# A change to a kernel

A Trainium2 kernel in Tile. Each change is traced through the code before it is run; then its result is given, and at the end why.

## The inputs

From the reference program:

~~~python
D_MODEL = 1024
BATCH = 1
SEQ = 2048
DEPTH = 2
N_MIXERS = 2
N_LAYERS_A = (DEPTH + 1) // 2
N_LAYERS_B = DEPTH // 2
MIX_WIDTH = D_MODEL
CONV_WIDTH = 3
CONV_GROUPS = 8
POOL_WINDOWS = (2, 4, 8, 16)
N_POOL_GROUPS = len(POOL_WINDOWS)
POOL_GROUP_DIM = MIX_WIDTH // N_POOL_GROUPS
PLE_DIM = 256
EPS = 1e-6
kernel_name = "hybrid_shortconv_pool_ple_trunk"
_drawn_inputs = setup_inputs
def setup_inputs(seed: int = 0) -> dict:
    key = jax.random.key(seed)
    ks = jax.random.split(key, 16)
    f32 = jnp.float32
    E, D, G = MIX_WIDTH, D_MODEL, POOL_GROUP_DIM
    nrm = lambda k, shape, fan_in: jax.random.normal(k, shape, f32) * (fan_in ** -0.5)
    gain = lambda k, shape: 1.0 + 0.02 * jax.random.normal(k, shape, f32)
    return {
        "x": jax.random.normal(ks[0], (BATCH, SEQ, D), f32),
        "p": jax.random.normal(ks[1], (DEPTH, BATCH, SEQ, PLE_DIM), f32),
        "norm_mix": gain(ks[2], (DEPTH, D)),
        "a_w_in": nrm(ks[3], (N_LAYERS_A, D, 4 * E), D),
        "a_w_conv": nrm(ks[4], (N_LAYERS_A, CONV_WIDTH, E), CONV_WIDTH),
        "a_w_out": nrm(ks[5], (N_LAYERS_A, E, D), E),
        "b_w_in": nrm(ks[6], (N_LAYERS_B, D, 2 * E), D),
        "b_w_grp": nrm(ks[7], (N_LAYERS_B, N_POOL_GROUPS, G, G), G),
        "b_scale": gain(ks[8], (N_LAYERS_B, E)),
        "b_w_out": nrm(ks[9], (N_LAYERS_B, E, D), E),
        "ple_norm": gain(ks[10], (DEPTH, D)),
        "ple_w_gate": nrm(ks[11], (DEPTH, D, D), D),
        "ple_w_proj": nrm(ks[12], (DEPTH, PLE_DIM, D), PLE_DIM),
        "final_norm": gain(ks[13], (D,)),
    }
def setup_inputs(seed=0):
    import zlib
    import numpy as np
    out = dict(_drawn_inputs(seed))
    spreads = {}
    factors = {'b_scale': 25.352, 'ple_norm': 29.417, 'final_norm': 7.523}
    for name, (base, spread) in spreads.items():
        noise = np.random.default_rng([zlib.crc32(name.encode()), seed]).standard_normal(out[name].shape)
        drawn = base * np.exp(spread * noise) if base else spread * noise
        out[name] = __import__('jax').numpy.asarray(drawn.astype(out[name].dtype))
    for name, factor in factors.items():
        out[name] = (out[name] * factor).astype(out[name].dtype)
    return out
~~~

## The kernel

This version passes the check below.

~~~python
from contextlib import ExitStack
import concourse.bass as bass
import concourse.tile as tile
from concourse import mybir
from concourse._compat import with_exitstack
from concourse.bass_utils import run_bass_kernel_spmd as _run
from concourse.masks import make_identity
F32 = mybir.dt.float32
BF16 = mybir.dt.bfloat16
F32R = mybir.dt.float32r
AF = mybir.ActivationFunctionType
ALU = mybir.AluOpType
P = 128
D = 1024
S = 2048
T = 512
KT = D // P
NCH = S // T
PLE = 256
EPS = 1e-6
WINDOWS = (2, 4, 8, 16)
HALO = 15
G_MIX, G_PLE, G_FIN, C_CONV, C_SCALE, C_INV = 0, 16, 32, 40, 64, 72
NPAR = C_INV + HALO
W_AIN = 0
W_AOUT = 32
W_GATE = (40, 50)
W_BZ = 60
W_BOUT = 68
W_UT = 76
W_GRP = 84
EVENS = (0, 2, 4, 6, 1, 3, 5, 7)
B_ORDER = tuple(range(KT - 1, -1, -1))
LOOK = 3
NWARM = 10
HK = D // 2
FOLDS = 3
LAG = 3
@with_exitstack
def trunk_kernel(ctx: ExitStack, tc: tile.TileContext, xT, xN, pT, wts, par, out):
    nc = tc.nc
    const = ctx.enter_context(tc.tile_pool(name="const", bufs=1))
    wring = ctx.enter_context(tc.tile_pool(name="wring", bufs=4))
    rawp = ctx.enter_context(tc.tile_pool(name="rawp", bufs=4))
    acts = ctx.enter_context(tc.tile_pool(name="acts", bufs=31))
    nx = ctx.enter_context(tc.tile_pool(name="nx", bufs=4))
    wk = ctx.enter_context(tc.tile_pool(name="wk", bufs=10))
    st = ctx.enter_context(tc.tile_pool(name="st", bufs=2))
    rbp = ctx.enter_context(tc.tile_pool(name="rbp", bufs=4))
    accp = ctx.enter_context(tc.tile_pool(name="accp", bufs=2))
    pm = ctx.enter_context(tc.tile_pool(name="pm", bufs=7, space=bass.MemoryType.PSUM))
    pst = ctx.enter_context(tc.tile_pool(name="pst", bufs=1, space=bass.MemoryType.PSUM))
    dram = ctx.enter_context(tc.tile_pool(name="dram", bufs=1, space=bass.MemoryType.DRAM))
    def wtile():
        return wk.tile([P, 528], F32, tag="wk", name="wk")
    par_sb = const.tile([P, NPAR], F32, name="par_sb")
    nc.sync.dma_start(out=par_sb, in_=par)
    def pcol(c):
        return par_sb[:, c:c + 1]
    ident2 = const.tile([P, 2, P], F32, name="ident2")
    for b in range(2):
        make_identity(nc, ident2[:, b, :])
    fold8 = const.tile([P, 8, 64], F32, name="fold8")
    for b in range(8):
        nc.gpsimd.tensor_tensor(out=fold8[:, b, :], in0=ident2[:, 0, 0:64], in1=ident2[:, 1, 64:128], op=ALU.add)
    ones_f = const.tile([P, 1], F32, name="ones_f")
    nc.vector.memset(ones_f, 1.0)
    ones_s = const.tile([P, P], F32, name="ones_s")
    nc.vector.memset(ones_s, 1.0)
    ones_r = const.tile([P, P], F32R, name="ones_r")
    nc.vector.tensor_copy(out=ones_r, in_=ones_s)
    nhalf = const.tile([P, 8], F32, name="nhalf")
    nc.vector.memset(nhalf, -0.5)
    uh = const.tile([P, KT, 2], F32, name="uh")
    nc.vector.memset(uh, 0.0)
    qh = const.tile([P, KT, HALO], F32, name="qh")
    nc.vector.memset(qh, 0.0)
    wcomb = [dram.tile([P, KT, P], F32, name=f"wcomb{j}", tag=f"wcomb{j}") for j in range(KT)]
    n_dram = [dram.tile([P, 7, T], F32, name=f"ndr{kk}", tag=f"ndr{kk}") for kk in range(4)]
    p_dram = {(i, ch): dram.tile([P, KT, T], F32, name=f"pdr{i}{ch}", tag=f"pdr{i}{ch}")
              for i in range(2) for ch in range(NCH - i)}
    h_dram = [dram.tile([P, KT, T], F32, name=f"hdr{ch}", tag=f"hdr{ch}") for ch in range(NCH)]
    s_dram = {("a", i): dram.tile([P, 2, D], F32, name=f"sda{i}", tag=f"sda{i}") for i in range(2 * KT)}
    so_dram = [dram.tile([P, 4, KT // 2, HK], F32, name=f"sdo{i}", tag=f"sdo{i}") for i in range(2)]
    y_dram = {(m, kk): dram.tile([P, 7, T], F32, name=f"ydr{m}{kk}", tag=f"ydr{m}{kk}")
              for m in range(4) for kk in range(4)}
    newest = [None]
    def load_raw(raw, src, parts=1):
        n = D // parts
        for i in range(parts):
            newest[0] = nc.sync.dma_start(out=raw[:, i * n:(i + 1) * n], in_=src[:, i * n:(i + 1) * n])
    def split_raw(raw, hi, lo, parts=1, eng=nc.vector, n=D):
        n = n // parts
        for i in range(parts):
            c = slice(i * n, (i + 1) * n)
            nc.scalar.copy(out=hi[:, c], in_=raw[:, c])
            eng.tensor_tensor(out=lo[:, c], in0=raw[:, c], in1=hi[:, c].bitcast(F32), op=ALU.subtract)
        return hi, lo
    def wpair(pool, tag):
        w = pool.tile([P, 2, D], F32R, tag=tag, name="w")
        return w[:, 0, :], w[:, 1, :]
    sums = {}
    def load_pair(i):
        for src in (wts[i], wts[i + 1]):
            raw = rawp.tile([P, D], F32, tag="raw", name="raw")
            load_raw(raw, src)
            yield raw
    def sums12(raw1, raw2):
        s12 = rawp.tile([P, D], F32, tag="raw", name="s12")
        nc.vector.tensor_tensor(out=s12[:, :HK], in0=raw2[:, :HK], in1=raw2[:, HK:], op=ALU.add)
        nc.vector.tensor_tensor(out=s12[:, HK:], in0=s12[:, :HK], in1=raw1[:, :HK], op=ALU.subtract)
        return s12
    def sums34(raw1, raw2, s12):
        nc.vector.tensor_tensor(out=raw1[:, :HK], in0=raw1[:, :HK], in1=raw2[:, :HK], op=ALU.subtract)
        nc.vector.tensor_tensor(out=raw1[:, HK:], in0=raw1[:, HK:], in1=s12[:, HK:], op=ALU.subtract)
        return raw1
    def prepare_sums(layer, i):
        base = (W_AOUT, W_BOUT)[layer] + 2 * i
        with tc.issue_after(newest[0].ins):
            w11, w12, w21, w22 = (fetch(wts[base + r][:, c * HK:(c + 1) * HK]) for r in range(2) for c in range(2))
        vec(w22, w21, w22, ALU.add)
        vec(w21, w11, w21, ALU.subtract)
        vec(w11, w22, w11, ALU.subtract)
        vec(w12, w12, w11, ALU.subtract)
        for n, sm in enumerate((w22, w11, w21, w12)):
            nc.sync.dma_start(out=so_dram[layer][:, n, i, :], in_=sm)
    def out_granule(layer, name, i):
        raw = rawp.tile([P, 2, HK], F32, tag="raw", name="raw")
        sel, off = {"x11": (0, 0), "x21": (0, HK), "t4": (1, HK)}.get(name, (None, 0))
        if sel is None:
            src = so_dram[layer][:, ("t1", "t2", "t3", "x22").index(name), 2 * i:2 * i + 2, :]
            nc.sync.dma_start(out=raw, in_=src)
        else:
            base = (W_AOUT, W_BOUT)[layer] + 4 * i + sel
            for c in range(2):
                nc.sync.dma_start(out=raw[:, c, :], in_=wts[base + 2 * c][:, off:off + HK])
        return split_raw(raw.rearrange("p a e -> p (a e)"), *wpair(wring, "w"))
    def first_sums(i, part):
        apart = i < 2
        if part == 0 and apart:
            raw = rawp.tile([P, D], F32, tag="raw", name="raw")
            load_raw(raw, wts[W_AIN + 2 * i])
            return split_raw(raw, *wpair(wring, "w"))
        if part == (1 if apart else 0):
            sums[i] = list(load_pair(W_AIN + 2 * i))
        raws = sums[i]
        if part == 0:
            return split_raw(raws[0], *wpair(wring, "w"))
        if part == 1:
            raws.append(sums12(*raws))
            nc.sync.dma_start(out=s_dram["a", i][:, 0, :], in_=raws[2])
            return split_raw(raws[2], *wpair(wring, "w"))
        if part == 2:
            sums34(*raws)
            nc.sync.dma_start(out=s_dram["a", i][:, 1, :], in_=raws[0])
            return split_raw(raws[0], *wpair(wring, "w"))
        hi, lo = wpair(wring, "w")
        return split_raw(raws[1][:, HK:], hi[:, :HK], lo[:, :HK], n=HK)
    def later_sums(i, part):
        raw = rawp.tile([P, D], F32, tag="raw", name="raw")
        n = HK if part == 3 else D
        nc.sync.dma_start(out=raw[:, :n], in_=(wts[W_AIN + 2 * i], s_dram["a", i][:, 0, :], s_dram["a", i][:, 1, :],
                                               wts[W_AIN + 2 * i + 1][:, HK:])[part])
        hi, lo = wpair(wring, "w")
        return split_raw(raw[:, :n], hi[:, :n], lo[:, :n], n=n)
    def load_granule(key):
        kind, idx = key
        if kind == "sum":
            sc, i, part = idx
            return later_sums(i, part) if sc else first_sums(i, part)
        if kind == "o":
            return out_granule(*idx)
        raw = rawp.tile([P, D], F32, tag="raw", name="raw")
        if kind == "comb":
            load_raw(raw, wcomb[idx].rearrange("p k e -> p (k e)"))
        else:
            load_raw(raw, pT[idx] if kind in ("p", "q") else wts[idx])
        if kind in ("p", "pt"):
            hi, lo = (new_act().rearrange("p a t -> p (a t)") for _ in range(2))
        else:
            hi, lo = wpair(wring, "w")
        return split_raw(raw, hi, lo)
    order = []
    def ple_order(layer, ch, p, w):
        return [(p, layer * NCH + ch)] + [(w, W_GATE[layer] + 8 + h) for h in range(2)]
    def filler_order(layer, ch):
        return ple_order(layer, ch, "q", "w")
    def fold_order(g):
        return [("w", W_GRP + g // 2), ("w", W_UT + 2 * g), ("w", W_UT + 2 * g + 1)]
    def sum_order(sc, n):
        r = [(0, 0), (1, 0)] + [(i, part) for i in range(2) for part in (1, 2, 3)]
        r += [(i, part) for i in range(2, n) for part in range(4)]
        return [("sum", (sc, i, part)) for i, part in r]
    OUT_NAMES = ("x11", "t2", "t1", "x22", "t3", "x21", "t4")
    def out_order(layer):
        return [("o", (layer, name, i)) for name in OUT_NAMES for i in range(2)]
    order += ple_order(0, 0, "p", "pt") + [("p", 1)]
    for sc in range(2):
        order += filler_order(0, 2) if sc else []
        order += sum_order(sc, 4)
        for i in range(4, 2 * KT, 2):
            order += fold_order(i // 2 - FOLDS) if sc == 0 and FOLDS <= i // 2 < FOLDS + 4 else []
            order += [("sum", (sc, i + r, part)) for r in range(2) for part in range(4)]
        order += filler_order(0, 3) if sc else filler_order(1, 0)
        order += out_order(0)
        order += [("w", W_GATE[0] + i) for t in range(2) for i in range(KT)]
        order += filler_order(1, 1 + sc)
        order += [g for j in B_ORDER for g in (("comb", j), ("w", W_BZ + j))]
        order += out_order(1)
        order += [("w", W_GATE[1] + i) for t in range(2 - sc) for i in range(KT)]
    order += [("p", 2 * NCH - 1)]
    for h in range(2):
        order += [("pt", W_GATE[1] + 8 + h)] + [("w", W_GATE[1] + 4 * h + i) for i in range(4)]
    loaded = []
    pos = [0]
    look = [LOOK]
    def prefetch(upto):
        while len(loaded) < len(order) and len(loaded) <= upto:
            loaded.append(load_granule(order[len(loaded)]))
    def next_granule(key):
        prefetch(pos[0] + look[0])
        assert order[pos[0]] == key, (order[pos[0]], key)
        w = loaded[pos[0]]
        pos[0] += 1
        return w
    def mm(ps, w, col, act, first, last, skip=False):
        wh, wl = w[0][:, col:col + P], w[1][:, col:col + P]
        ah, al = act
        nc.tensor.matmul(out=ps, lhsT=wh, rhs=ah, start=first, stop=False, skip_group_check=skip)
        nc.tensor.matmul(out=ps, lhsT=wh, rhs=al, start=False, stop=False, skip_group_check=skip)
        nc.tensor.matmul(out=ps, lhsT=wl, rhs=ah, start=False, stop=last, skip_group_check=skip)
    hooks = []
    def nop(*_):
        pass
    def psum():
        return pm.tile([P, T], F32, tag="mm", name="mm")
    def dense_w(w, a, c0=0, c1=T, ps=None):
        ps = psum() if ps is None else ps
        for k in range(KT):
            mm(ps, w, k * P, (a[k][:, 0, c0:c1], a[k][:, 1, c0:c1]), k == 0, k == KT - 1)
        if hooks:
            hooks.pop(0)()
        return ps
    def dense(key, a):
        return dense_w(next_granule(key), a)
    def new_act():
        return acts.tile([P, 2, T], F32R, tag="act", name="act")
    def split_act(y):
        a = new_act()
        nc.scalar.copy(out=a[:, 0, :], in_=y)
        nc.vector.tensor_tensor(out=a[:, 1, :], in0=y, in1=a[:, 0, :].bitcast(F32), op=ALU.subtract)
        return a
    def split_scaled(h, gcol):
        a = new_act()
        nc.scalar.activation(out=a[:, 0, :], in_=h, func=AF.Copy, scale=pcol(gcol))
        nc.vector.scalar_tensor_tensor(out=a[:, 1, :], in0=h, scalar=pcol(gcol), in1=a[:, 0, :].bitcast(F32),
                                       op0=ALU.mult, op1=ALU.subtract)
        return a
    class Stat:
        def __init__(self, n=T):
            self.cols = n
            self.nb = n // P
            self.acc = accp.tile([P, T], F32, tag="acc", name="acc")
            self.n = 0
            self.rb = None
        def add(self, h, eng=None, sq_eng=None):
            acc = self.acc[:, :self.cols]
            if self.n == 0:
                nc.scalar.activation(out=acc, in_=h, func=AF.Square)
            else:
                sq = wtile()[:, :self.cols]
                if sq_eng is None:
                    nc.scalar.activation(out=sq, in_=h, func=AF.Square)
                else:
                    sq_eng.tensor_tensor(out=sq, in0=h, in1=h, op=ALU.mult)
                (eng or nc.gpsimd).tensor_tensor(out=acc, in0=acc, in1=sq, op=ALU.add)
            self.n += 1
        def fin1(self):
            hi = st.tile([P, T], F32R, tag="dg", name="acc_hi")
            nc.scalar.copy(out=hi, in_=self.acc)
            lo = st.tile([P, T], F32R, tag="dg", name="acc_lo")
            nc.vector.tensor_tensor(out=lo, in0=self.acc, in1=hi.bitcast(F32), op=ALU.subtract)
            tot = pst.tile([P, 8, 64], F32, tag="st", name="tot")
            for i, part in enumerate((hi, lo)):
                nc.tensor.matmul(out=tot.rearrange("p a b -> p (a b)"), lhsT=ones_r, rhs=part,
                                 start=i == 0, stop=i == 1)
            self.root(tot)
        def root(self, tot):
            own = wtile()[:, :T].rearrange("p (a b) -> p a b", b=64)
            nc.vector.tensor_tensor(out=own, in0=tot, in1=fold8, op=ALU.mult)
            ms = st.tile([P, 8], F32, tag="ms8", name="ms8")
            nc.vector.tensor_reduce(out=ms, in_=own, axis=mybir.AxisListType.X, op=ALU.add)
            nc.vector.tensor_scalar(out=ms, in0=ms, scalar1=1.0 / D, scalar2=EPS, op0=ALU.mult, op1=ALU.add)
            r = st.tile([P, 8], F32, tag="r8", name="r8")
            nc.gpsimd.tensor_tensor(out=r, in0=ms, in1=nhalf, op=ALU.pow)
            rs = st.tile([P, 8], F32R, tag="rs", name="rs")
            nc.vector.tensor_copy(out=rs, in_=r)
            nc.vector.tensor_tensor(out=rs[64:, :], in0=r[64:, :], in1=rs[64:, :].bitcast(F32), op=ALU.subtract)
            self.dg = st.tile([P, 8, 64], F32R, tag="dg", name="dg")
            nc.vector.tensor_tensor(out=self.dg, in0=fold8, in1=rs.bitcast(F32).unsqueeze(2).to_broadcast([P, 8, 64]),
                                    op=ALU.mult)
        def fin2(self):
            bc = pst.tile([P, T], F32, tag="st", name="bc")
            nc.tensor.matmul(out=bc, lhsT=ones_r, rhs=self.dg.rearrange("p a b -> p (a b)"), start=True, stop=True)
            self.rb = rbp.tile([P, T], F32, tag="rb", name="rb")
            nc.scalar.copy(out=self.rb, in_=bc)
        def fin_fast(self):
            nb = self.nb
            tot = pst.tile([P, T], F32, tag="st", name="tot")
            for b in range(nb):
                nc.tensor.matmul(out=tot[:, b:b + 1], lhsT=self.acc[:, b * P:(b + 1) * P], rhs=ones_f,
                                 start=True, stop=True)
            ms = st.tile([P, 4], F32, tag="ms", name="ms")
            nc.vector.tensor_scalar(out=ms[:, :nb], in0=tot[:, 0:nb], scalar1=1.0 / D, scalar2=EPS,
                                    op0=ALU.mult, op1=ALU.add)
            r = st.tile([P, 4], F32, tag="r", name="r")
            nc.gpsimd.tensor_tensor(out=r[:, :nb], in0=ms[:, :nb], in1=nhalf[:, :nb], op=ALU.pow)
            dg = st.tile([P, 4, P], F32, tag="dg", name="dg")
            nc.vector.tensor_tensor(out=dg[:, :nb, :], in0=ident2[:, :nb, :],
                                    in1=r[:, :nb].unsqueeze(2).to_broadcast([P, nb, P]), op=ALU.mult)
            bc = pst.tile([P, T], F32, tag="st", name="bc")
            nc.tensor.matmul(out=bc[:, :self.cols], lhsT=ones_s, rhs=dg[:, :nb, :].rearrange("p a b -> p (a b)"),
                             start=True, stop=True)
            return bc[:, :self.cols]
    def spread(r, c):
        dg = st.tile([P, 4, P], F32, tag="dg", name="dgx")
        for i in range(0, 4, 2):
            nc.vector.tensor_tensor(out=dg[:, i:i + 2, :], in0=ident2,
                                    in1=r[:, c + i:c + i + 2].unsqueeze(2).to_broadcast([P, 2, P]), op=ALU.mult)
        bc = pst.tile([P, T], F32, tag="st", name="bc")
        nc.tensor.matmul(out=bc, lhsT=ones_s, rhs=dg.rearrange("p a b -> p (a b)"), start=True, stop=True)
        rb = rbp.tile([P, T], F32, tag="rb", name="rb")
        nc.scalar.copy(out=rb, in_=bc)
        return rb
    def load_state(src):
        for i in range(0, KT, 2):
            h = acts.tile([P, 2, T], F32, tag="act", name="h")
            nc.sync.dma_start(out=h, in_=src[:, i:i + 2, :])
            yield h
    def tiles(pairs):
        return [h[:, r, :] for h in pairs for r in range(2)]
    def fold(g):
        wg, *u = [next_granule(key) for key in fold_order(g)]
        for half in range(2):
            both = rawp.tile([P, 2, 4, P], F32, tag="raw", name="wc")
            for kk in range(4):
                k = half * 4 + kk
                ps = pm.tile([P, 2, P], F32, tag="mm", name="mm")
                for c in range(2):
                    col = ((g % 2) * 2 + c) * PLE
                    mm(ps.rearrange("p a b -> p (a b)"), u[c], k * P,
                       (wg[0][:, col:col + PLE], wg[1][:, col:col + PLE]), c == 0, c == 1)
                nc.scalar.copy(out=both[:, :, kk, :], in_=ps)
            for i in range(2):
                nc.sync.dma_start(out=wcomb[2 * g + i][:, half * 4:half * 4 + 4, :], in_=both[:, i, :, :])
    def product(ps, w, col, x, first, kks=range(4)):
        for n, kk in enumerate(kks):
            mm(ps, w, col + kk * P, (x[kk][:, 0, :], x[kk][:, 1, :]), first and n == 0, n == 3, skip=not first)
    def copied(ps):
        c = wtile()[:, :T]
        nc.scalar.copy(out=c, in_=ps)
        return c
    def added(ps, c):
        o = wtile()[:, :T]
        nc.vector.tensor_tensor(out=o, in0=ps, in1=c, op=ALU.add)
        return o
    def pair_steps(sc, i, X):
        pa, pb = psum(), psum()
        w = next_granule(("sum", (sc, i, 0)))
        product(pa, w, 0, X("x11"), True)
        product(pb, w, HK, X("x21"), True)
        c1 = copied(pa)
        m1 = added(pb, c1)
        yield
        w = next_granule(("sum", (sc, i, 1)))
        product(pa, w, HK, X("t2"), False)
        c2 = copied(pa)
        pc = psum()
        product(pc, w, 0, X("t1"), True)
        c5 = copied(pc)
        yield
        w = next_granule(("sum", (sc, i, 2)))
        product(pa, w, 0, X("t3"), False)
        n2 = added(pa, c5)
        product(pc, w, HK, X("x22"), False)
        m2 = added(pc, c2)
        w = next_granule(("sum", (sc, i, 3)))
        product(pa, w, 0, X("t4"), False)
        yield m1, m2, pa, n2
    def pair_of(steps):
        for r in steps:
            if r:
                return r
    def mixer_a(sc, X, Y, later):
        def steps(j, i):
            return pair_steps(sc, 2 * j + i, X)
        cv_steps = steps(0, 0)
        due = []
        for j in range(KT):
            zb_steps = steps(j, 1)
            if j == 0:
                next(cv_steps)
                next(zb_steps)
                look[0] = LOOK
                if sc == 0:
                    rb = list(row_stats(0))[-1]
                    rb2 = []
                    for t in range(2):
                        rb2.append(rbp.tile([P, T], F32, tag="rb", name="rb2"))
                        nc.scalar.activation(out=rb2[t], in_=rb[t], func=AF.Square)
            cs1, cs2, v1, v2 = pair_of(cv_steps)
            us = []
            for t, (c, v) in enumerate(((cs1, v1), (cs2, v2))):
                u = wtile()
                if sc == 0:
                    vec(c, c, rb2[t], ALU.mult)
                nc.gpsimd.tensor_copy(out=u[:, 0:2], in_=uh[:, j, :] if t == 0 else us[0][:, T:T + 2])
                nc.vector.tensor_tensor(out=u[:, 2:2 + T], in0=v, in1=c, op=ALU.mult)
                us.append(u)
            if sc == 0:
                nc.gpsimd.tensor_copy(out=uh[:, j, :], in_=us[1][:, T:T + 2])
            if j:
                next(zb_steps)
            next(zb_steps)
            cvs = []
            for u in us:
                cv = wtile()
                nc.scalar.activation(out=cv[:, :T], in_=u[:, 0:T], func=AF.Copy, scale=pcol(C_CONV + j))
                for t in (1, 2):
                    nc.vector.scalar_tensor_tensor(out=cv[:, :T], in0=u[:, t:t + T],
                                                   scalar=pcol(C_CONV + 8 * t + j),
                                                   in1=cv[:, :T], op0=ALU.mult, op1=ALU.add)
                cvs.append(cv)
            for args in due:
                Y.add(*args)
            due = []
            if j == KT - 1:
                Y.begin(later)
            z1, z2, b1, b2 = pair_of(zb_steps)
            if sc == 0 and FOLDS <= j + 1 < FOLDS + 4:
                fold(j + 1 - FOLDS)
            if j + 1 < KT:
                cv_steps = steps(j + 1, 0)
                next(cv_steps)
            for i in () if sc else ((), (0,), (1,), (2,), (3,), (4, 5), (6, 7), ())[j]:
                prepare_sums(*divmod(i, KT // 2))
            for t, (z, b) in enumerate(((z1, b1), (z2, b2))):
                cv = cvs[t][:, :T]
                if sc == 0:
                    vec(z, z, rb[t], ALU.mult)
                    vec(cv, cv, rb[t], ALU.mult)
                zs = wtile()[:, :T]
                nc.scalar.activation(out=zs, in_=z, func=AF.Sigmoid)
                nc.vector.tensor_tensor(out=zs, in0=z, in1=zs, op=ALU.mult)
                nc.vector.tensor_tensor(out=cv, in0=cv, in1=zs, op=ALU.mult)
                if j % 2 == t == 0:
                    yt = [acts.tile([P, 2, T], F32, tag="act", name="y") for _ in range(2)]
                nc.vector.tensor_tensor(out=yt[t][:, j % 2, :], in0=b, in1=cv, op=ALU.mult)
            if j % 2:
                due.append((j // 2, yt))
        for args in due:
            Y.add(*args)
    NAMES = ("x11", "x21", "t2", "t1", "t3", "x22", "t4")
    SLOT = {"x11": 0, "x21": 1, "t3": 2, "x22": 3, "t2": 4, "t1": 5, "t4": 6}
    class Operands:
        def __init__(self, make):
            self.make = make
            self.have = {name: [] for name in NAMES}
        def ahead(self, n):
            for name in self.have:
                while n and len(self.have[name]) < 4:
                    self.have[name].append(self.make(name, len(self.have[name])))
                    n -= 1
        def __call__(self, name):
            have = self.have[name]
            while len(have) < 4:
                have.append(self.make(name, len(have)))
            return have
    def normed(out, x, k, rb):
        nc.vector.scalar_tensor_tensor(out=out, in0=x, scalar=pcol(G_MIX + k), in1=rb, op0=ALU.mult, op1=ALU.mult)
    def vec(out, in0, in1, op):
        nc.vector.tensor_tensor(out=out, in0=in0, in1=in1, op=op)
    def first_operand(x):
        def gained(out, x, k, y, op):
            nc.vector.scalar_tensor_tensor(out=out, in0=x, scalar=pcol(G_MIX + k), in1=y, op0=ALU.mult, op1=op)
        def make(name, kk):
            k1, k2 = 2 * kk, 2 * kk + 1
            n11, n21 = x[0][k1], x[0][k2]
            if name == "x11":
                return split_scaled(n11, G_MIX + k1)
            if name == "x21":
                return split_scaled(n21, G_MIX + k2)
            n12, n22 = x[1][k1], x[1][k2]
            if name == "x22":
                return split_scaled(n22, G_MIX + k2)
            if name == "t2":
                nc.scalar.activation(out=n12, in_=n12, func=AF.Copy, scale=pcol(G_MIX + k1))
                gained(n12, n22, k2, n12, ALU.subtract)
                gained(n11, n11, k1, n12, ALU.add)
            if name == "t1":
                gained(n21, n21, k2, n11, ALU.subtract)
                gained(n11, n22, k2, n11, ALU.subtract)
            return split_act({"t2": n11, "t1": n11, "t3": n12, "t4": n21}[name])
        return make
    def combine(n, to, stay=False):
        n11, n12, n21, n22 = (n[t][:, r, :] for r in range(2) for t in range(2))
        nc.sync.dma_start(out=to[:, 0:2, :], in_=n[0])
        vec(n12, n22, n12, ALU.subtract)
        nc.sync.dma_start(out=to[:, 2:4, :], in_=n[1])
        a = acts.tile([P, 2, T], F32, tag="act", name="tn")
        t4 = acts.tile([P, 2, T], F32, tag="act", name="tn")[:, 0, :] if stay else wtile()[:, :T]
        vec(a[:, 0, :], n12, n11, ALU.add)
        vec(a[:, 1, :], n22, a[:, 0, :], ALU.subtract)
        nc.sync.dma_start(out=to[:, 4:6, :], in_=a)
        vec(t4, n21, a[:, 0, :], ALU.subtract)
        nc.sync.dma_start(out=to[:, 6, :], in_=t4)
        return {"x11": n11, "x21": n21, "x22": n22, "t2": a[:, 0, :], "t1": a[:, 1, :], "t3": n12, "t4": t4}
    def prepare(kk, rbs):
        n = []
        for t in range(2):
            x = acts.tile([P, 2, T], F32, tag="act", name="xn")
            nc.sync.dma_start(out=x, in_=xT[2 + t, :, 2 * kk:2 * kk + 2, :])
            for r in range(2):
                normed(x[:, r, :], x[:, r, :], 2 * kk + r, rbs[t])
            n.append(x)
        combine(n, n_dram[kk])
    def fetch(src):
        n = nx.tile([P, T], F32, tag="n", name="n")
        nc.sync.dma_start(out=n, in_=src)
        return n
    def second_operand(name, kk):
        return split_act(fetch(n_dram[kk][:, SLOT[name], :]))
    class Outputs:
        def __init__(self, m, kks):
            self.m, self.kks, self.here = m, kks, {}
            self.have = {name: {} for name in OUT_NAMES}
        def x(self, name):
            have = self.have[name]
            for kk in self.kks:
                if kk not in have:
                    have[kk] = self.make(name, kk)
            return have
        def add(self, kk, yt):
            stay = kk == self.kks[-1]
            n = combine(yt[::-1], y_dram[self.m, kk], stay)
            if stay:
                self.here[kk] = n
        def begin(self, src):
            for name in OUT_NAMES[:2]:
                for kk in self.kks[:3]:
                    self.have[name][kk] = self.make(name, kk)
            self.later = list(load_state(src))
        def make(self, name, kk):
            if kk in self.here:
                return split_act(self.here[kk][name])
            return split_act(fetch(y_dram[self.m, kk][:, SLOT[name], :]))
    def mixer_b(acts_b, ss, Y, sc, extra, later):
        for j in B_ORDER:
            if j == B_ORDER[-1]:
                Y.begin(later)
            w = next_granule(("comb", j))
            qs = [dense_w(w, a) for a in acts_b]
            w = next_granule(("w", W_BZ + j))
            zs = [dense_w(w, a) for a in acts_b]
            if j % 2:
                yt = [acts.tile([P, 2, T], F32, tag="act", name="y") for _ in range(2)]
            halo = qh[:, j, :]
            for t in range(2):
                q = mixer_b_tile(sc, t, ss[t].rb, j, qs[t], zs[t], halo, yt[t][:, j % 2, :])
                halo = q[:, T:T + HALO]
            if sc == 0:
                nc.gpsimd.tensor_copy(out=qh[:, j, :], in_=halo)
            if j % 2 == 0:
                Y.add(j // 2, yt)
            extra(KT - 1 - j)
    def mixer_b_tile(sc, t, rb, j, q_ps, z_ps, halo, y):
        w = WINDOWS[j // 2]
        q = wtile()
        nc.gpsimd.tensor_copy(out=q[:, 0:HALO], in_=halo)
        nc.vector.tensor_tensor(out=q[:, HALO:HALO + T], in0=q_ps, in1=rb, op=ALU.mult)
        end = HALO + T
        cur, step = q, 1
        while step < w:
            lo = HALO - (w - 2 * step)
            nxt = wtile()
            nc.vector.tensor_tensor(out=nxt[:, lo:end], in0=cur[:, lo:end], in1=cur[:, lo - step:end - step],
                                    op=ALU.add)
            cur, step = nxt, 2 * step
        d = wtile()
        lo = 0
        if sc == t == 0:
            lo = w - 1
            nc.vector.tensor_tensor(out=d[:, 0:lo], in0=cur[:, HALO:HALO + lo], in1=par_sb[:, C_INV:C_INV + lo],
                                    op=ALU.mult)
            nc.vector.tensor_tensor(out=d[:, 0:lo], in0=d[:, 0:lo], in1=q[:, HALO:HALO + lo], op=ALU.subtract)
        nc.vector.scalar_tensor_tensor(out=d[:, lo:T], in0=cur[:, HALO + lo:end], scalar=1.0 / w,
                                       in1=q[:, HALO + lo:end], op0=ALU.mult, op1=ALU.subtract)
        z = wtile()
        nc.vector.tensor_tensor(out=z[:, :T], in0=z_ps, in1=rb, op=ALU.mult)
        sg = wtile()
        nc.scalar.activation(out=sg[:, :T], in_=z[:, :T], func=AF.Sigmoid)
        nc.vector.tensor_tensor(out=z[:, :T], in0=z[:, :T], in1=sg[:, :T], op=ALU.mult)
        nc.vector.scalar_tensor_tensor(out=y, in0=d[:, :T], scalar=pcol(C_SCALE + j), in1=z[:, :T],
                                       op0=ALU.mult, op1=ALU.mult)
        return q
    def mixer_out(layer, Y, src):
        hs = [None, tiles(Y.later)]
        s = Stat(), Stat()
        a = [None] * KT, [None] * KT
        pu = [psum() for _ in range(KT // 2)]
        pv = [None] * (KT // 2)
        def take(ps, t, k, last=False):
            nc.vector.tensor_tensor(out=hs[t][k], in0=ps, in1=hs[t][k], op=ALU.add)
            if last:
                a[t][k] = split_scaled(hs[t][k], G_PLE + 8 * layer + k)
                s[t].add(hs[t][k], nc.vector if s[t].n == KT - 1 else nc.gpsimd)
        for n, name in enumerate(OUT_NAMES):
            if name == "t1":
                hs[0] = tiles(list(load_state(src)))
            x = Y.x(name)
            for later in OUT_NAMES[n + 1:n + 2]:
                Y.x(later)
            for i in range(KT // 2):
                if i % 2 == 0:
                    w = next_granule(("o", (layer, name, i // 2)))
                if name in ("t3", "x21"):
                    ps = psum()
                    if name == "t3":
                        pv[i] = ps
                else:
                    ps = pv[i] if name == "t4" else pu[i]
                product(ps, w, i % 2 * HK, x, name in ("x11", "t3", "x21"), Y.kks)
                take(ps, *{"x11": (1, 2 * i), "t2": (1, 2 * i + 1), "t1": (0, 2 * i + 1), "x22": (0, 2 * i, True),
                           "t3": (0, 2 * i + 1, True), "x21": (1, 2 * i, True), "t4": (1, 2 * i + 1, True)}[name])
            if name == "x21":
                s[0].fin1()
        hooks.extend([s[0].fin2, s[1].fin1, nop, s[1].fin2])
        return a, hs, s
    def ple_half(layer, ch, pt, wp, h):
        for k in range(4 * h, 4 * h + 4):
            ps = psum()
            for i in range(2):
                mm(ps, wp, ((k % 4) * 2 + i) * P,
                   (pt[0][:, i * T:(i + 1) * T], pt[1][:, i * T:(i + 1) * T]), i == 0, i == 1)
            e = wtile()[:, :T]
            nc.scalar.copy(out=e, in_=ps)
            nc.sync.dma_start(out=p_dram[layer, ch][:, k, :], in_=e)
    def filler(layer, ch, *between):
        keys = filler_order(layer, ch)
        pt = next_granule(keys[0])
        for h in range(2):
            ple_half(layer, ch, pt, next_granule(keys[1 + h]), h)
            for f in between[h:h + 1]:
                f()
    def embedded(layer, ch, k):
        return fetch(p_dram[layer, ch][:, k, :])
    def gate_out(g_ps, p_ps, h, rb, c0, c1):
        t = wtile()[:, :c1 - c0]
        nc.vector.tensor_tensor(out=t, in0=g_ps, in1=rb[:, c0:c1], op=ALU.mult)
        nc.scalar.activation(out=t, in_=t, func=AF.Sigmoid)
        nc.vector.tensor_tensor(out=t, in0=p_ps, in1=t, op=ALU.mult)
        nc.vector.tensor_tensor(out=h[:, c0:c1], in0=h[:, c0:c1], in1=t, op=ALU.add)
    def gate_mm(w, wp, pt, a, k, c0, c1):
        n = c1 - c0
        if 2 * n <= T:
            both = pm.tile([P, 2, n], F32, tag="mm", name="mm")
            g_ps, p_ps = both[:, 0, :], both[:, 1, :]
        else:
            g_ps, p_ps = psum(), psum()
        dense_w(w, a, c0, c1, g_ps)
        for i in range(2):
            mm(p_ps, wp, ((k % 4) * 2 + i) * P, (pt[0][:, i * T + c0:i * T + c1], pt[1][:, i * T + c0:i * T + c1]),
               i == 0, i == 1)
        return g_ps, p_ps
    def gate(layer, ch, a, hs, s_in, extra):
        s = Stat()
        held = []
        for k in range(KT):
            held.append((k, dense(("w", W_GATE[layer] + k), a), embedded(layer, ch, k)))
            if s_in.rb is None:
                continue
            for kk, g_ps, e in held:
                gate_out(g_ps, e, hs[kk], s_in.rb, 0, T)
                s.add(hs[kk])
                extra(kk)
            held = []
        return s
    def scale_out(ch, hs, rb, k, c0, c1):
        nc.vector.scalar_tensor_tensor(out=hs[k][:, c0:c1], in0=hs[k][:, c0:c1], scalar=pcol(G_FIN + k), in1=rb,
                                       op0=ALU.mult, op1=ALU.mult)
        nc.sync.dma_start(out=out[ch, :, k, c0:c1], in_=hs[k][:, c0:c1])
    def finals(ch, hs, s):
        def last():
            s.fin2()
            for k in range(KT):
                scale_out(ch, hs, s.rb, k, 0, T)
        return [s.fin1, nop, last]
    def gate_last(layer, ch, a, hs, s_in):
        pt = next_granule(("p", layer * NCH + ch))
        base = W_GATE[layer]
        half = T // 2
        ss = [Stat(half), Stat(half)]
        held, ws, wps, roots = [], {}, {}, []
        seq = []
        for i in range(KT + LAG):
            if i < KT:
                seq.append((i, 0))
            if i >= LAG:
                seq.append((i - LAG, 1))
        on_pool = (1, 3)
        def root(hf):
            c0, c1 = hf * half, (hf + 1) * half
            for k in on_pool:
                nc.scalar.activation(out=hs[k][:, c0:c1], in_=hs[k][:, c0:c1], func=AF.Copy, scale=pcol(G_FIN + k))
            bc = ss[hf].fin_fast()
            rb = rbp.tile([P, T], F32, tag="rb", name="rb")
            nc.scalar.copy(out=rb[:, :half], in_=bc)
            return bc, rb
        def finish(hf, bc, rb):
            c0, c1 = hf * half, (hf + 1) * half
            for q in range(2):
                o = acts.tile([P, 4, half], F32, tag="act", name="o")
                for i in range(4):
                    k = 4 * q + i
                    if k in on_pool:
                        nc.gpsimd.tensor_tensor(out=o[:, i, :], in0=hs[k][:, c0:c1], in1=rb[:, :half], op=ALU.mult)
                    else:
                        nc.vector.scalar_tensor_tensor(out=o[:, i, :], in0=hs[k][:, c0:c1], scalar=pcol(G_FIN + k),
                                                       in1=bc, op0=ALU.mult, op1=ALU.mult)
                if q == 0:
                    nc.sync.dma_start(out=out[ch, :, 0:4, c0:c1], in_=o)
                else:
                    for i in range(0, 4, 2):
                        nc.sync.dma_start(out=out[ch, :, 4 + i:6 + i, c0:c1], in_=o[:, i:i + 2, :])
        for k, hf in seq:
            if hf == 0:
                if k % 4 == 0:
                    wps[k // 4] = next_granule(("pt", base + 8 + k // 4))
                ws[k] = next_granule(("w", base + k))
            c0, c1 = hf * half, (hf + 1) * half
            held.append((k, hf) + gate_mm(ws[k], wps[k // 4], pt, a, k, c0, c1))
            if s_in.rb is None:
                continue
            for kk, h2, g_ps, p_ps in held:
                b0, b1 = h2 * half, (h2 + 1) * half
                gate_out(g_ps, p_ps, hs[kk], s_in.rb, b0, b1)
                ss[h2].add(hs[kk][:, b0:b1], nc.vector)
                if kk == KT - 1:
                    roots.append(root(h2))
            held = []
        finish(0, roots[0][1][:, :half], roots[0][1])
        finish(1, *roots[1])
    warm = pst.tile([P, T], F32, tag="st", name="warm")
    wsrc = wk.tile([P, T], BF16, tag="wk", name="wsrc")
    nc.vector.memset(wsrc, 1.0)
    for i in range(NWARM):
        nc.tensor.matmul(out=warm, lhsT=wsrc[:, :P], rhs=wsrc, start=True, stop=True)
    look[0] = 1
    x = []
    def load_chunk(t):
        x.append([])
        for both in load_state(xT[t]):
            x[t].extend(both[:, i, :] for i in range(2))
    prefetch(3)
    load_chunk(0)
    pt = next_granule(("p", 0))
    wps = [next_granule(("pt", W_GATE[0] + 8 + h)) for h in range(2)]
    for ch in range(2):
        for h in range(2):
            ple_half(0, ch, pt, wps[h], h)
        if ch == 0:
            pt = next_granule(("p", 1))
    X = Operands(first_operand(x))
    X("x11")
    load_chunk(1)
    X("x21")
    X("t2")
    def row_stats(sc):
        ssum = st.tile([P, 8], F32, tag="ssum", name="ssum")
        for j in range(KT):
            t = acts.tile([P, D], F32, tag="act", name="xr")
            nc.sync.dma_start(out=t, in_=xN[sc * KT + j])
            nc.scalar.activation(out=t, in_=t, func=AF.Square, accum_out=ssum[:, j:j + 1])
            if j == KT - 1:
                ms = st.tile([P, 8], F32, tag="ms8", name="ms8")
                nc.vector.tensor_scalar(out=ms, in0=ssum, scalar1=1.0 / D, scalar2=EPS, op0=ALU.mult, op1=ALU.add)
                r = st.tile([P, 8], F32, tag="r8", name="r8")
                nc.gpsimd.tensor_tensor(out=r, in0=ms, in1=nhalf, op=ALU.pow)
                yield spread(r, 0), spread(r, 4)
            else:
                yield
    rbs = []
    row_steps = row_stats(1)
    def gather(j):
        rbs.extend(next(row_steps) or ())
    def between_b(j):
        if j < 2:
            for i in range(4):
                gather(4 * j + i)
        elif j < 6:
            prepare(j - 2, rbs)
    def keep(ch, hs, k):
        nc.sync.dma_start(out=h_dram[ch][:, k, :], in_=hs[k])
    for sc in range(2):
        chs = (2 * sc, 2 * sc + 1)
        Y = Outputs(2 * sc, (0, 1, 2, 3))
        mixer_a(sc, X, Y, xT[chs[1]])
        filler(*((0, 3) if sc else (1, 0)))
        a, hs, s = mixer_out(0, Y, xT[chs[0]])
        ab, ss = ([], []), []
        for t, ch in enumerate(chs):
            def after_gate(k):
                ab[t].append(split_scaled(hs[t][k], G_MIX + 8 + k))
                keep(ch, hs[t], k)
            ss.append(gate(0, ch, a[t], hs[t], s[t], after_gate))
            if t == 0:
                hooks.extend([ss[0].fin1, nop, ss[0].fin2])
        filler(1, 1 + sc, ss[1].fin1, ss[1].fin2)
        Y = Outputs(2 * sc + 1, (3, 2, 1, 0))
        mixer_b(ab, ss, Y, sc, nop if sc else between_b, h_dram[chs[1]])
        a, hs, s = mixer_out(1, Y, h_dram[chs[0]])
        if sc == 0:
            X = Operands(second_operand)
        def ahead(k):
            if sc == 0 and (t == 0 or k % 2):
                X.ahead(1)
        for t, ch in enumerate(chs):
            if ch == NCH - 1:
                look[0] = 1
                gate_last(1, ch, a[t], hs[t], s[t])
                break
            g = gate(1, ch, a[t], hs[t], s[t], ahead)
            if t == 0:
                hooks.extend(finals(ch, hs[t], g))
                continue
            fin1, _, fin2 = finals(ch, hs[t], g)
            filler(0, 2, fin1, fin2)
def kernel(x, p, norm_mix, a_w_in, a_w_conv, a_w_out, b_w_in, b_w_grp, b_scale, b_w_out,
           ple_norm, ple_w_gate, ple_w_proj, final_norm):
    import numpy as np
    import concourse.bacc as bacc
    (x, p, norm_mix, a_w_in, a_w_conv, a_w_out, b_w_in, b_w_grp, b_scale, b_w_out,
     ple_norm, ple_w_gate, ple_w_proj, final_norm) = (
        np.asarray(t) for t in (x, p, norm_mix, a_w_in, a_w_conv, a_w_out, b_w_in, b_w_grp, b_scale, b_w_out,
                                ple_norm, ple_w_gate, ple_w_proj, final_norm))
    def chunks(t, nk):
        return t.reshape(NCH, T, nk, P).transpose(0, 3, 2, 1)
    def granules(w):
        n = w.shape[1] // P
        return w.reshape(KT, P, n, P).transpose(2, 1, 0, 3).reshape(n, P, D)
    xT = chunks(x[0], KT)
    xN = x[0].reshape(2 * KT, P, D)
    pT = np.stack([chunks(p[i, 0], 2) for i in range(2)]).reshape(2 * NCH, P, 2 * T)
    def evens_first(g):
        return g.reshape(-1, P, KT, P)[:, :, list(EVENS)].reshape(-1, P, D)
    ain = evens_first(granules(a_w_in[0])).reshape(4, KT, P, D)
    parts = [ain[[1, 2, 3, 0]].transpose(1, 0, 2, 3).reshape(32, P, D), evens_first(granules(a_w_out[0]))]
    for i in range(2):
        proj = ple_w_proj[i].reshape(2, P, 2, 4, P).transpose(2, 1, 3, 0, 4).reshape(2, P, D)
        parts += [granules(ple_w_gate[i]), proj]
    parts += [granules(b_w_in[0][:, D:]), evens_first(granules(b_w_out[0]))]
    parts += [b_w_in[0][:, :D].T.reshape(KT, P, D),
              b_w_grp[0].reshape(2, 2, 2, P, 256).transpose(0, 3, 1, 2, 4).reshape(2, P, D)]
    wts = np.concatenate(parts, axis=0)
    def cols(v):
        return v.reshape(-1, P).T
    inv = np.broadcast_to((1.0 / np.arange(1, HALO + 1)).astype(np.float32), (P, HALO))
    par = np.concatenate([cols(norm_mix), cols(ple_norm), cols(final_norm), cols(a_w_conv[0]), cols(b_scale[0]), inv],
                         axis=1)
    nc = bacc.Bacc("TRN2", target_bir_lowering=False, num_devices=1, dynamic_dma_scratch_size=1024)
    arrays, aps = {}, []
    for name, arr in (("xT", xT), ("xN", xN), ("pT", pT), ("wts", wts), ("par", par)):
        arr = np.ascontiguousarray(arr)
        arrays[f"in_{name}_dram"] = arr
        aps.append(nc.dram_tensor(f"in_{name}_dram", arr.shape, F32, kind="ExternalInput").ap())
    aps.append(nc.dram_tensor("out_0_dram", (NCH, P, KT, T), F32, kind="ExternalOutput").ap())
    with tile.TileContext(nc, schedule_with_timeline_sim=True) as tc:
        trunk_kernel(tc, *aps)
    r = _run(nc, [arrays], core_ids=[0])
    o = r.results[0]["out_0_dram"]
    return np.ascontiguousarray(o.transpose(0, 3, 2, 1)).reshape(1, S, D)
~~~

## The check

Each version is built for the chip and then run in the instruction-level simulator with its race detector on. The run must end, and the outputs must be finite and agree with the reference within bounds. A version can fail by a data race, a semaphore race, a deadlock, NaN or inf, wrong values, a read of memory that it has not written, or a refusal by the build. The simulator fills memory that was never written with NaN and refuses most reads of bytes that still belong to an earlier tile. Tile gives a tile its slot at its first write; tiles of one tag take their slots in the order in which the code first writes them, while other ready work may be reordered; a deadlock over slots is found when the kernel is built. The race detector takes semaphore waits and drains, with what follows from them, as order. Queue order serves between TensorE's matmuls and transposes, except in the row-tile case below; on another engine it does not order a compute instruction's write after an earlier compute instruction's read, whatever the distance. It also counts as data races, when nothing orders them, two engines on one PSUM bank and 32-partition quadrant, reads included; two matmuls from different row tiles of one tiling mode into one bank and quadrant; and two Pool instructions in which different Q7 cores both read or both write the same 16 partitions, the cores being counted from each operand's start partition. A wait on an engine's compute instruction covers its earlier compute instructions. Most reads of SBUF or PSUM bytes last written under another tensor's name are refused, padding included.

## Change 1, to the kernel above

~~~diff
--- before.py
+++ after.py
@@ -40,9 +40,9 @@
 def trunk_kernel(ctx: ExitStack, tc: tile.TileContext, xT, xN, pT, wts, par, out):
     nc = tc.nc
     const = ctx.enter_context(tc.tile_pool(name="const", bufs=1))
-    wring = ctx.enter_context(tc.tile_pool(name="wring", bufs=4))
+    wring = ctx.enter_context(tc.tile_pool(name="wring", bufs=5))
     rawp = ctx.enter_context(tc.tile_pool(name="rawp", bufs=4))
-    acts = ctx.enter_context(tc.tile_pool(name="acts", bufs=31))
+    acts = ctx.enter_context(tc.tile_pool(name="acts", bufs=29))
     nx = ctx.enter_context(tc.tile_pool(name="nx", bufs=4))
     wk = ctx.enter_context(tc.tile_pool(name="wk", bufs=10))
     st = ctx.enter_context(tc.tile_pool(name="st", bufs=2))
~~~

### Trace

1. The diff in order.
 - Hunk 1a: pool `wring`, tag "w", goes from 4 to 5 slots. Each slot is `[P, 2, D]` F32R, 2*1024*4 = 8192 B per partition.
 - Hunk 1b: pool `acts`, tag "act", goes from 31 to 29 slots. Its tiles are `[P, 2, T]`, `[P, D]` or `[P, 4, half]`, all 4096 B per partition.
 - No instruction, index, shape, PSUM bank or semaphore is written differently.

2. Space. `wring` adds 8192 B; `acts` gives back 2*4096 = 8192 B. The net growth is 0 B, so the SBUF total is that of the passing version.

3. `wring` with 5 slots. Does a further slot upset the order of weights? `wpair(wring, "w")` is still called in the order of `order`, and `next_granule` asserts the key. `LOOK` and `look[0]` are unchanged, so the loads are emitted at the same places. One more slot only lets a granule be written earlier. The raw tiles still come from `rawp` with 4 slots. Nothing fails here.

4. `acts` at the start. `prefetch(3)` makes 2+2+2+2 = 8 tiles for p and pt. `load_chunk(0)` makes 4, `X("x11")` 4, `load_chunk(1)` 4, `X("x21")` 4, `X("t2")` 4: 28 in all. The 8 p/pt tiles end with the `ple_half(0, ch, ...)` calls, leaving 20. The 8 `xr` tiles of `row_stats(0)` each live from one load to one Square, so they pass through.

5. `acts` while operands are finished, in `mixer_a` j = 0. Part 1 makes t1: 24. Part 2 makes t3: 28 (8 x tiles plus 20 operands). Then x22 for kk = 0 is the 29th tile; it is the last reader of `x[1]` pair 0, since t1 and t3 came earlier, so that slot returns before kk = 1. After four trips the count is 28. t4 repeats this: kk = 0 is the 29th, and its `n21` is the last use of `x[0]` pair 0. So 29 slots just suffice here, and 28 tiles remain: seven names times four.

6. How long do those 28 stay? `Operands.__call__` returns the same lists for every call of `pair_steps`, and `product(pa, w, 0, X("x11"), True)` through `X("t4")` runs for each i up to 15. Their last readers are the matmuls of j = 7. None can be released before that.

7. The next acts tiles come at j = 0: `yt = [acts.tile([P, 2, T], F32, tag="act", name="y") for _ in range(2)]`. `yt[0]` is first written at t = 0 and takes slot 29. `yt[1]` is first written at t = 1 and needs a 30th. Could `yt[0]` be released first? Its readers are in `combine(yt[::-1], ...)`, run by `Y.add` from `due` at j = 2, where `vec(n12, n22, n12, ALU.subtract)` and `vec(a[:, 0, :], n12, n11, ALU.add)` mix both tiles; `yt[0]` also still needs its half for j = 1. `combine` therefore needs `yt[1]` written, and then one more tile "tn". The demand is 28 + 2 + 1 = 31, exactly the old count.

8. Could the work run on to j = 7 with `yt[1]` waiting, so that operands are freed? The blocked `nc.vector.tensor_tensor(out=yt[t][:, j % 2, :], in0=b, in1=cv, ...)` keeps its inputs.
 - j = 0, t = 1 holds wk tiles `cv` and `n2`: 2.
 - j = 1, t = 1 again: 4.
 - j = 2 wants new y tiles, which come later in the tag's order, so both halves block: two `cv` and one `n2` make 7 wk tiles, and `pa` holds one PSUM bank.
 - j = 3 likewise: 10 wk tiles, all of `wk` with `bufs=10`, and two banks.
 The copies and sums of j = 4 have no wk slot, so the matmuls of j = 7 never come. Reordering ready work cannot lift this. The cycle is: `yt[1]` waits for an operand slot, the operands wait for later matmuls, and these wait for wk tiles held by the blocked writes.

9. Remaining places, briefly. Later phases reuse the same `mixer_a` for sc = 1 with the same 28 operands, so they would need 31 as well. No read is given a new writer, and no ordering edge is removed, so neither a race nor stale data is suggested.

10. Weighing. The space balance is exact and the ring is harmless. The shortage of acts slots in the first trip of `mixer_a` is certain on every schedule: 30 tiles must be live at once, where 29 exist. Forecast: the build finds a slot deadlock at the second y tile.

Verdict before the run: it deadlocks (chance of passing: 3 in 100).

### Result

The version deadlocked.

~~~text
DeadlockException: Deadlock detected!
Tile y_868 (needed by I-876, InstTensorTensor from kernel.py::458) is waiting for a slot of tag 'act' of pool 'acts' (bufs=29); all of that tag's slots are held by act_389, act_392, act_395, act_398, act_409, act_412, act_415, act_418, act_424, act_430, act_436, act_442, act_605, act_610, act_615, act_620, act_643, act_646, act_649, act_652, act_669, act_672, act_675, act_678, act_698, act_701, act_704, act_707, y_867.
Tile w_1630 (needed by I-1631, InstTensorCopy from kernel.py::96) is waiting for a slot of tag 'w' (without tag= or offset=, a tile's tag is its name) of pool 'wring' (bufs=5); all of that tag's slots are held by w_1268, w_1412, w_1418, w_1493, w_1596.
Tile mm_1706 (needed by I-1707, InstMatmult from kernel.py::229) is waiting for a slot of tag 'mm' (without tag= or offset=, a tile's tag is its name) of pool 'pm' (bufs=7); all of that tag's slots are held by mm_1266, mm_1318, mm_1491, mm_1492, mm_1577, mm_1654, mm_1655.
Tile raw_1762 (needed by I-1763, InstDMACopy from kernel.py::91) is waiting for a slot of tag 'raw' (without tag= or offset=, a tile's tag is its name) of pool 'rawp' (bufs=4); all of that tag's slots are held by raw_1556, raw_1558, raw_1687, raw_1729.
If the tiles on a line above must be live at the same time, raise bufs= for their tag or give some of them another tag.
  line 877, in kernel: with tile.TileContext(nc, schedule_with_timeline_sim=True) as tc:
~~~

## Trying a fix

Steps 7 and 8 found it: the message's y_868 for line 458 wants a slot of `act`, bufs=29, held by 28 operands and y_867. A repair must hold both y tiles with five `wring` slots; `tn` can go in place, and `wk` can pay for slot 30.

~~~diff
--- before.py
+++ after.py
@@ -43,7 +43,7 @@
     wring = ctx.enter_context(tc.tile_pool(name="wring", bufs=5))
     rawp = ctx.enter_context(tc.tile_pool(name="rawp", bufs=4))
-    acts = ctx.enter_context(tc.tile_pool(name="acts", bufs=29))
+    acts = ctx.enter_context(tc.tile_pool(name="acts", bufs=30))
     nx = ctx.enter_context(tc.tile_pool(name="nx", bufs=4))
-    wk = ctx.enter_context(tc.tile_pool(name="wk", bufs=10))
+    wk = ctx.enter_context(tc.tile_pool(name="wk", bufs=8))
     st = ctx.enter_context(tc.tile_pool(name="st", bufs=2))
     rbp = ctx.enter_context(tc.tile_pool(name="rbp", bufs=4))
@@ -508,12 +508,15 @@
         vec(n12, n22, n12, ALU.subtract)
         nc.sync.dma_start(out=to[:, 2:4, :], in_=n[1])
-        a = acts.tile([P, 2, T], F32, tag="act", name="tn")
-        t4 = acts.tile([P, 2, T], F32, tag="act", name="tn")[:, 0, :] if stay else wtile()[:, :T]
-        vec(a[:, 0, :], n12, n11, ALU.add)
-        vec(a[:, 1, :], n22, a[:, 0, :], ALU.subtract)
-        nc.sync.dma_start(out=to[:, 4:6, :], in_=a)
-        vec(t4, n21, a[:, 0, :], ALU.subtract)
-        nc.sync.dma_start(out=to[:, 6, :], in_=t4)
-        return {"x11": n11, "x21": n21, "x22": n22, "t2": a[:, 0, :], "t1": a[:, 1, :], "t3": n12, "t4": t4}
+        t2, t1, t4 = n11, n22, n21
+        if stay:
+            a = acts.tile([P, 2, T], F32, tag="act", name="tn")
+            t2, t1 = a[:, 0, :], a[:, 1, :]
+            t4 = acts.tile([P, 2, T], F32, tag="act", name="tn")[:, 0, :]
+        vec(t2, n12, n11, ALU.add)
+        vec(t1, n22, t2, ALU.subtract)
+        vec(t4, n21, t2, ALU.subtract)
+        for slot, v in ((4, t2), (5, t1), (6, t4)):
+            nc.sync.dma_start(out=to[:, slot, :], in_=v)
+        return {"x11": n11, "x21": n21, "x22": n22, "t2": t2, "t1": t1, "t3": n12, "t4": t4}
     def prepare(kk, rbs):
         n = []
@@ -823,5 +826,5 @@
             X = Operands(second_operand)
         def ahead(k):
-            if sc == 0 and (t == 0 or k % 2):
+            if sc == 0 and (t == 0 and k != 6 or k % 2):
                 X.ahead(1)
         for t, ch in enumerate(chs):
~~~

`mixer_a` now peaks at 28 + 2 = 30 acts tiles; skipping `ahead` at k = 6 keeps the gate at 16 + 8 + 6 = 30. Counted in code order, `wk` peaks at 7 of 8. Space changes by 8192 - 4096 - 4224 = -128 B against the passing version. The new risk is overwriting y tiles after their DMAs, which Tile orders by their tracked reads; another missed slot count is the remaining doubt. Chance of passing: 88 in 100.

The patched version passed the check.

The run confirms that 30 `acts` slots and 8 `wk` slots pass with `wring` kept at 5; the patched version was not run on a chip. The patch cures the fault for the check. It gives up one `acts` slot, two `wk` slots and one early operand at k = 6, and the in-place sums now wait for the DMAs that read the y tiles. No run tested the k = 6 skip alone, so its need is not proven.

## Why change 1 failed

The deciding rule is that a tag needs as many slots as it has tiles that cannot be released before one another; it comes from the code, and the message bears it out. Before the change, `bufs=31` covered the operands, both y tiles and "tn" exactly. `combine` needs both y tiles written before it can free either, and the operands could not be waited out.

On a chip. The build stops while the instructions are being ordered, so no program exists and nothing reaches a chip.

The trace in hindsight. Step 7 decided it. The message bears out 30 of its 31 tiles, the 28 operands and the two y tiles; the 31st, "tn", is counted from the code alone. One detail of step 7 is false: with `yt[::-1]`, n12 and n22 are the two halves of `yt[0]`, so `vec(n12, n22, n12, ALU.subtract)` does not mix both tiles; `vec(a[:, 0, :], n12, n11, ALU.add)` does, and its conclusion holds. Step 9's "the same 28 operands" is wrong too: for sc = 1 `X` is a new `Operands(second_operand)`, again seven names times four.

Step 8 is false in how the stall spreads: "j = 3 likewise: 10 wk tiles, all of `wk` with `bufs=10`". The `Y.add` of j = 2 comes before `n2` of that trip, and its wk tile `t4` depends on the blocked y tile, so later wk tiles stop at j = 2, with blocked y writes holding 4 wk tiles from j = 0 and 1. The message has no line for tag 'wk'; it shows 'mm' with all 7 held. The later matmuls likely wait for PSUM banks left undrained behind `t4`.

The demand of 31 belonged to the code as written, not to the two y tiles: the patched version writes the sums of `combine` into the y tiles, except for the last pair, and passes with 30.

To carry over. When slots are taken from a pool shared by long-lived operands and loop outputs, count the operands live until the last trip, plus the outputs and any helper tile needed to release them, against `bufs`. Then follow code order within each other tag to see whether any work could free a slot.
